# A change to a kernel

A Trainium2 kernel in raw Bass. Each change is traced through the code before it is run; then its result is given, and at the end why.

## The inputs

From the reference program:

~~~python
D_MODEL = 1024
BATCH = 1
SEQ = 1024
DEPTH = 1
HEAD_DIM = 64
NSA_HEADS = 4
NSA_KV_HEADS = 1
NSA_GROUP = NSA_HEADS // NSA_KV_HEADS
CMP_BLOCK = 32
CMP_STRIDE = 16
SEL_BLOCK = 32
SEL_TOPK = 4
WINDOW = 512
FORCE_SCORE = 1.0e4
S5_WIDTH = 256
S5_GROUP = 16
S5_GROUPS = S5_WIDTH // S5_GROUP
S5_STATE = 64
SB_HEADS = 4
D_FF = 2048
CONV_WIDTH = 3
Q_BLOCK = 128
NORM_EPS = 1e-6
NEG_INF = -1e30
N_BRANCHES = 3
NSA_Q = NSA_HEADS * HEAD_DIM
NSA_KV = NSA_KV_HEADS * HEAD_DIM
SB_WIDTH = SB_HEADS * HEAD_DIM
OFF_NSA_Q = 0
OFF_CMP = OFF_NSA_Q + NSA_Q
OFF_SEL = OFF_CMP + 2 * NSA_KV
OFF_WIN = OFF_SEL + 2 * NSA_KV
OFF_NSA_G = OFF_WIN + 2 * NSA_KV
OFF_S5 = OFF_NSA_G + NSA_HEADS * 3
OFF_SB = OFF_S5 + S5_WIDTH
OFF_MG = OFF_SB + 3 * SB_WIDTH
IN_COLS = OFF_MG + N_BRANCHES * D_MODEL
kernel_name = 'hybrid_nsa_s5_stickbreak_convffn'
~~~

The reference program's inputs, by name, type and shape:

~~~text
x: float32 [1, 1024, 1024]
norm_mix: float32 [1, 1024]
w_in: float32 [1, 1024, 4748]
nsa_q_gain: float32 [1, 64]
nsa_k_gain: float32 [1, 3, 64]
cmp_pe: float32 [1, 32, 64]
cmp_wk: float32 [1, 1, 32, 64, 64]
cmp_wv: float32 [1, 1, 32, 64, 64]
s5_a_re: float32 [1, 16, 64]
s5_a_im: float32 [1, 16, 64]
s5_log_dt: float32 [1, 16]
s5_b_re: float32 [1, 16, 64, 16]
s5_b_im: float32 [1, 16, 64, 16]
s5_c_re: float32 [1, 16, 16, 64]
s5_c_im: float32 [1, 16, 16, 64]
s5_d: float32 [1, 16, 16]
s5_w_glu: float32 [1, 256, 256]
w_br_nsa: float32 [1, 256, 1024]
w_br_s5: float32 [1, 256, 1024]
w_br_sb: float32 [1, 256, 1024]
w_out: float32 [1, 1024, 1024]
norm_ffn: float32 [1, 1024]
w_up: float32 [1, 1024, 4096]
conv_w: float32 [1, 3, 4096]
conv_b: float32 [1, 4096]
w_down: float32 [1, 2048, 1024]
~~~

## The kernel

This version passes the check below. Parts that the changes do not touch are left out, as marked.

~~~python
from contextlib import ExitStack
import concourse.bass as bass
from concourse import mybir
F32 = mybir.dt.float32
F32R = mybir.dt.float32r
BF16 = mybir.dt.bfloat16
I32 = mybir.dt.int32
ALU = mybir.AluOpType
ACT = mybir.ActivationFunctionType
AX = mybir.AxisListType
P = 128
D = 1024
L = 1024
KC = D // P
TB = L // P
HALF = 512
HD = 64
NH = 4
# ... lines 19 to 27 left out
SCALE = HD ** -0.5
# ... lines 29 to 57 left out
def program(nc, x, norm_mix, w_in, nsa_q_gain, nsa_k_gain, cmp_pe, cmp_wk, cmp_wv,
# ... lines 59 to 61 left out
    with ctx:
# ... lines 63 to 66 left out
        ps = ctx.enter_context(nc.psum_tensor("ps", [P, 8, HALF], F32))
# ... lines 68 to 84 left out
        gain1 = sb("gain1", [P, KC])
# ... lines 86 to 114 left out
        uT = arena2[:, :].rearrange("p (a n) -> p a n", a=2)
        s5w = merged[:, :, :].rearrange("p a n -> p (a n)")
        u_chunk = s5w[:, 0:2048].rearrange("p (g s c) -> p g s c", g=16, s=8)
        y_chunk = s5w[:, 0:2048].rearrange("p (s g c) -> p s g c", s=8, g=16)
        u_grp = s5w[:, 2048:4096].rearrange("p (g j) -> p g j", g=16)
        toep = s5w[:, 4096:6144].rearrange("p (g n) -> p g n", g=16)
        w_in_st = s5w[:, 6144:8192].rearrange("p (r i n) -> p r i n", r=2, i=8)
# ... lines 122 to 124 left out
        e_pow = [work0[:, 1024 * r:1024 * (r + 1)].rearrange("p (i m c) -> p i m c", i=8, m=8) for r in range(2)]
# ... lines 126 to 134 left out
        b_bar = [a3(1024, 128), a3(1152, 128)]
        c_own = [a3(1280, 128), a3(1408, 128)]
        p_rev = [a3(1536 + 64 * i, 64).rearrange("p (i m) -> p i m", i=8) for i in range(2)]
        p_nat = [a3(1664 + 64 * i, 64).rearrange("p (i m) -> p i m", i=8) for i in range(2)]
        g_lag = a3(1792, 256)
        tab = [a3(2048 + 1024 * r, 1024).rearrange("p (i j) -> p i j", i=8) for r in range(2)]
        btmp = [a3(2048 + 128 * i, 128) for i in range(4)]
        craw = [a3(2560, 128), a3(2688, 128)]
        braw = [a3(2816, 128), a3(2944, 128)]
        def sm(i, n=8):
            return small[:, 8 * i:8 * i + n]
        def er(k, ri):
            return small[:, 352 + 80 * ri + 8 * k:360 + 80 * ri + 8 * k]
# ... lines 148 to 151 left out
        qS = arena1[:, 0:2048].rearrange("p (a n) -> p a n", a=2)
        kS = arena1[:, 2048:4096].rearrange("p (a n) -> p a n", a=2)
        vS = arena1[:, 4096:6144].rearrange("p (a n) -> p a n", a=8)
# ... lines 155 to 160 left out
        for g, (h, q) in enumerate(UNITS):
# ... lines 162 to 166 left out
        UNIT_END = {c: g for c, (g, *rest) in enumerate(STEPS) if c == NS - 1 or STEPS[c + 1][0] != g}
# ... lines 168 to 205 left out
        def S(name):
            if name not in sems:
                sems[name] = sem(name)
            return sems[name]
# ... lines 210 to 225 left out
        def prod_before(p):
            return prod_after[p - 1] if p else 0
        landed, per_slot = [], [0, 0]
        for p, (kind, arg) in enumerate(PANELS):
# ... lines 230 to 237 left out
        last_of = {(n, br): c for c, (n, br, kb) in enumerate(BLOCKS)}
# ... lines 239 to 248 left out
        for k, op in enumerate(max_units(0)):
# ... lines 250 to 252 left out
        for n in range(TB):
            nb = len(blocks("win", n)) + len(blocks("sel", n))
            mx = max_units(n + 1) if n + 1 < TB else []
            for i in range(nb):
# ... lines 257 to 268 left out
                for k, op in enumerate(now[2:]):
# ... lines 270 to 284 left out
                eng.wait_ge(S("y_ready"), 8 * (d // 8 + 1))
            else:
                eng.wait_ge(S("dn_used"), d + 1 - d // 8)
        @block.sync
        def _(eng):
# ... lines 290 to 299 stand in the diff
                load(gain2[:, :], norm_ffn[0].rearrange("(c p) -> p c", p=P))
                load(qgain[:, :], nsa_q_gain[0:1, :].broadcast_to((P, HD)))
                load(kgain[:, :, :].rearrange("p a b -> p (a b)"),
                     nsa_k_gain[0:1].rearrange("o a b -> o (a b)").broadcast_to((P, 3 * HD)))
                for b in range(2):
                    load(peT[64 * b:64 * b + 64, :], cmp_pe[0].rearrange("l d -> d l"))
# ... lines 306 to 311 stand in the diff
                dst = raw[:, p % 2, :]
                landing = S(f"w_in{p % 2}")
                if kind == "col":
                    eng.dma_start(dst[:, 0:1024].rearrange("p (k n) -> p k n", k=KC),
                                  w_in[0, :, arg:arg + P].rearrange("(k p) n -> p k n", p=P)).then_inc(landing, 16)
                elif kind == "row":
                    c0, i = arg
                    eng.dma_start(dst[:, 0:1024].rearrange("p (k n) -> p k n", k=4),
                                  w_in[0, i * 512:(i + 1) * 512, c0:c0 + 256].rearrange("(k p) n -> p k n", p=P)
                                  ).then_inc(landing, 16)
                elif kind == "gates":
                    eng.dma_start(dst[:, 0:96].rearrange("p (k n) -> p k n", k=KC),
                                  w_in[0, :, arg:arg + 12].rearrange("(k p) n -> p k n", p=P)).then_inc(landing, 16)
                elif kind == "merge":
                    b, j = arg
                    c0 = OFF_MG + b * D + j * P
                    eng.dma_start(dst[:, 0:1024].rearrange("p (k n) -> p k n", k=KC),
                                  w_in[0, :, c0:c0 + P].rearrange("(k p) n -> p k n", p=P)).then_inc(landing, 16)
                    eng.dma_start(dst[:, 1024:1280].rearrange("p (k n) -> p k n", k=2),
                                  w_mix[b][0, :, j * P:(j + 1) * P].rearrange("(k p) n -> p k n", p=P)
                                  ).then_inc(landing, 16)
                else:
                    g, i = arg
# ... lines 335 to 342 stand in the diff
                    eng.wait_ge(S("lag_read"), 1)
                    for m in range(S5_CHUNK):
                        eng.dma_start(lag_dram[:, :, S5_CHUNK - 1 - m, :],
                                      g_lag[16 * m:16 * m + 16, :].rearrange("p (g x) -> p g x", g=16)
                                      ).then_inc(S("lag_out"), 16)
# ... lines 348 to 354 left out
                if p == 9:
                    eng.wait_ge(S("s5_y_ps"), 4)
                    load(wglu.rearrange("p (k n) -> p k n", k=2), s5_w_glu[0].rearrange("(k p) n -> p k n", p=P), "wglu_in")
# ... lines 358 to 361 left out
                if p == P_OUT + 1:
                    eng.wait_ge(S("mT_lo"), KC)
# ... lines 364 to 367 left out
            def load_up(j, k):
                eng.dma_start(raw[:, k, 0:1024].rearrange("p (k n) -> p k n", k=KC),
# ... lines 370 to 405 left out
        def _(eng):
# ... lines 407 to 422 left out
            def split(p, n, s_in, v_in, s_hi, s_lo):
                eng.wait_ge(s_in, v_in)
                eng.tensor_tensor(wh[:, p, 0:n], raw[:, p, 0:n], zero1[:, 0:1].broadcast_to((P, n)),
                                  ALU.add).then_inc(s_hi[0], 1)
                eng.wait_ge(*s_hi)
                eng.tensor_tensor(wl[:, p, 0:n], raw[:, p, 0:n], wh[:, p, 0:n].bitcast(F32),
                                  ALU.subtract).then_inc(s_lo, 1)
            def split_panel(p):
                if p >= 2:
                    eng.wait_ge(S("prod"), prod_after[p - 2] + (p == 2))
# ... lines 433 to 495 left out
            for k in range(2):
                eng.wait_ge(S("prod"), prod_after[NP - 2 + k])
# ... lines 498 to 506 left out
                    dn_consumed(eng, d - 2)
                split(d % 2, 1024, S(f"dn_in{d % 2}"), 16 * (d // 2 + 1), (S("dn_hi"), d + 1), S("dn_split"))
        @block.tensor
        def _(eng):
            mm = eng.matmul
            def mm3(out_, ah, al, bh, bl, first, last):
# ... lines 513 to 521 stand in the diff
                    elif tag == "n2":
                        eng.wait_ge(S("x2_part"), TB + g + 1)
                    for k in range(4):
                        t = 4 * hf + k
                        eng.wait_ge(S(tag + "xn"), t + 1)
                        ins = eng.transpose(ps[:, n_bank(g), k * P:(k + 1) * P],
                                            xn[t % 6][:, c * P:(c + 1) * P], ident[:, :])
# ... lines 529 to 539 stand in the diff
                    ins.then_inc(S("prod"), 1)
            def row_panels(p, bank_free):
                for i in range(2):
                    panel_ready(p + i)
                    s = (p + i) % 2
                    for b in range(4):
                        if i == 0:
                            bank_free(b)
                        for r in range(2):
                            tb = 2 * b + r
                            for k in range(4):
                                kc = 4 * i + k
                                t = slice(tb * P, (tb + 1) * P)
                                w = slice(k * 256, (k + 1) * 256)
                                ins = mm3(ps[:, b, r * 256:(r + 1) * 256], hTh[:, kc, t], hTl[:, kc, t],
                                          wh[:, s, w], wl[:, s, w], kc == 0 and r == 0, kc == KC - 1)
                        if i == 1:
                            ins.then_inc(S("prod"), 1)
                    if i == 0:
                        ins.then_inc(S("prod"), 1)
            def merge_piece(q, piece):
# ... lines 561 to 563 left out
                if piece < 2:
                    panel_ready(p)
# ... lines 566 to 569 left out
                    col_half(p, piece, b0 + piece)
# ... lines 571 to 573 left out
            def branch_half(q, hf):
# ... lines 575 to 580 left out
                elif q == 16:
# ... lines 582 to 585 left out
                for k in range(2):
                    w = slice(1024 + k * P, 1024 + (k + 1) * P)
                    t = slice(hf * HALF, (hf + 1) * HALF)
                    ins = mm3(ps[:, b0 + 2 + hf, :], wh[:, s, w], wl[:, s, w], br_h[:, k, t], br_l[:, k, t],
                              k == 0, k == 1)
                ins.then_inc(S("prod"), 1)
            def c_transposes():
                eng.wait_ge(S("cpack_ready"), 1)
                for k in range(4):
# ... lines 595 to 608 stand in the diff
                    m = 2 * p + hf
                    eng.wait_ge(S("main_free"), max(4, m - 3))
# ... lines 611 to 618 stand in the diff
                                 cT[ri][:, 32 * i:32 * i + 32], start=i == 0 and ri == 0, stop=ri == 1,
# ... lines 620 to 627 stand in the diff
                                            ident[:, :])
# ... lines 629 to 636 stand in the diff
            def grp_transposes():
                eng.wait_ge(S("uc_read"), 4)
                for b in range(4):
                    for k in range(4):
                        ins = eng.transpose(ps[:, 4 + b, k * P:(k + 1) * P],
# ... lines 642 to 648 stand in the diff
                            i = 4 * hf + k
                            for g2 in range(2):
                                ins = mm(ps[64 * g2:64 * g2 + 64, 4 + 2 * hf + ri, k * P:(k + 1) * P],
                                         w_in_st[:, ri, i, 64 * g2:64 * g2 + 64], u_grp[:, 2 * i + g2, :],
                                         start=k == 0, stop=True, skip_group_check=True)
                    ins.then_inc(S("v_ps"), 1)
            def s5_outputs():
# ... lines 656 to 658 left out
                for b in range(4):
                    for k in range(4):
                        g = 2 * (b // 2 * 4 + k) + b % 2
                        mm(ps[:, 4 + b, k * P:(k + 1) * P], u_grp[:, g, :], toep[:, g, :], start=k == 0, stop=False,
                           skip_group_check=True)
                for hf in range(2):
                    eng.wait_ge(S("x_ready"), hf + 1)
                    for k in range(4):
                        i = 4 * hf + k
                        for ri in range(2):
                            for g2 in range(2):
                                r = slice(64 * g2, 64 * g2 + 64)
                                ins = mm(ps[:, 4 + 2 * hf + g2, k * P:(k + 1) * P], x_st[ri][r, i, :],
                                         c_pow[ri][r, i, :, :].rearrange("p m c -> p (m c)"),
                                         start=False, stop=ri == 1, skip_group_check=True)
                                if k == 3 and ri == 1:
# ... lines 675 to 683 left out
            def glu():
                eng.wait_ge(S("wglu_in"), 16)
                for k in range(4):
                    oc, hf = k // 2, k % 2
                    eng.wait_ge(S("yg_ready"), 2)
                    for kc in range(2):
                        ins = mm(ps[:, 4 + k, :], wglu[:, kc * 256 + oc * P:kc * 256 + (oc + 1) * P],
# ... lines 691 to 703 stand in the diff
            def sb_z(c):
                g, h, n, kb, nb, first = STEPS[c]
                r = slice(64 * (h % 2), 64 * (h % 2) + 64)
                if c >= 2:
                    eng.wait_ge(S("keep_done"), c - 1)
                diag = kb + nb == n + 1
                ins = mm(ps[:, c % 2, c_left(c):HALF], qS[r, h // 2, n * P:(n + 1) * P],
                         kS[r, h // 2, kb * P:(kb + nb) * P], start=True, stop=not diag, skip_group_check=True)
                if diag:
                    ins = mm(ps[:, c % 2, HALF - P:HALF], ident16[:, :], strict_mask[:, :], start=False, stop=True,
# ... lines 714 to 722 left out
            def sb_pv(c):
# ... lines 724 to 727 left out
                for i in range(nb):
                    t = c_left(c) + i * P
                    ins = mm(ps[64 * (h % 2):64 * (h % 2) + 64, 3, n % 4 * P:(n % 4 + 1) * P],
                             vS[:, kb + i, h * HD:(h + 1) * HD], wT[c % 2][:, t:t + P],
                             start=i == 0 and (kb > 0 or n < 4), stop=i == nb - 1 and kb == 0, skip_group_check=True)
                ins.then_inc(S("pv_done"), 1)
            def sb_fill(q, k):
                p = merge_panel(q)
                if k < 8:
                    hf = k // 4
                    if k == 0:
                        panel_ready(p)
# ... lines 740 to 744 left out
                    col_half(p, hf, 4 + hf, k % 4)
# ... lines 746 to 748 left out
            eng.wait_ge(S("main_free"), 16)
# ... lines 750 to 767 left out
            panel_ready(p)
            for hf in range(2):
                eng.wait_ge(S("keep_done"), NS)
                col_half(p, hf, hf)
            def q_bank(b):
                if b < 2:
                    eng.wait_ge(S("main_free"), 17 + b)
# ... lines 775 to 777 left out
            row_panels(p + 3, lambda b: eng.wait_ge(S("main_free"), 19 + b))
            panel_ready(p + 5)
            for hf in range(2):
                eng.wait_ge(S("main_free"), 23 + hf)
                for kc in range(KC):
                    w = slice(kc * 12, kc * 12 + 12)
                    t = slice(hf * HALF, (hf + 1) * HALF)
                    ins = mm3(ps[0:12, hf, :], wh[:, (p + 5) % 2, w], wl[:, (p + 5) % 2, w],
                              hTh[:, kc, t], hTl[:, kc, t], kc == 0, kc == KC - 1)
                ins.then_inc(S("prod"), 1)
# ... lines 788 to 803 left out
            for b in range(2):
                r = slice(64 * b, 64 * b + 64)
                if b == 0:
                    eng.wait_ge(S("gates_ready"), 1)
                else:
                    eng.wait_ge(S("main_free"), 24)
                for l in range(32):
                    ins = mm(ps[0:N_CMP, b, 0:HD], cmp_in[r, l, :], cmp_w[r, l, :], start=l == 0, stop=l == 31)
                ins.then_inc(S("cmp_done"), 1)
            eng.wait_ge(S("kcmp_normed"), 1)
            eng.wait_ge(S("main_free"), 25)
            eng.transpose(ps[0:HD, 2, 0:N_CMP], kcn, ident[0:N_CMP, 0:N_CMP]
                          ).then_inc(S("kcmpT_ps"), 1)
            def fill(k):
                q, r = 6 + k // 10, k % 10
                p = merge_panel(q)
                if r < 8:
                    hf = r // 4
                    if r == 0:
                        panel_ready(p)
# ... lines 824 to 828 left out
                    col_half(p, hf, hf, r % 4)
# ... lines 830 to 837 left out
                for k in range(2):
                    w = slice(1024 + k * P, 1024 + (k + 1) * P)
                    t = slice(hf * HALF, (hf + 1) * HALF)
                    ins = mm3(ps[:, 2 if q >= 8 else 2 + hf, :], wh[:, p % 2, w], wl[:, p % 2, w], br_h[:, k, t], br_l[:, k, t],
                              k == 0, k == 1)
                ins.then_inc(S("prod"), 1)
# ... lines 844 to 848 left out
            def x_free(i):
                if i < 2:
                    eng.wait_ge(S("cs_read"), 2)
                elif i - 2 in (4, 9):
# ... lines 853 to 857 left out
            for op in PLAN:
# ... lines 859 to 861 left out
                elif kind == "q":
# ... lines 863 to 907 left out
                elif kind == "max":
                    br, h, gr = op[2:]
                    kb = blocks(br, n)
                    part = kb[4 * gr:4 * gr + 4]
# ... lines 912 to 917 left out
                    w = len(part) * P
                    edge, diag = br == "win" and part[0] == n - 4, part[-1] == n
                    ins = mm(ps[:, 6, 0:w], qT[0:rows, n, h, :], kT[0:rows, part[0] * P:part[0] * P + w],
                             start=True, stop=not (edge or diag), skip_group_check=True)
                    if edge:
                        ins = mm(ps[:, 6, 0:P], ident16[:, :], edge_mask[:, :], start=False, stop=True,
                                 skip_group_check=True)
                    if diag:
                        ins = mm(ps[:, 6, w - P:w], ident16[:, :], diag_mask[:, :], start=False, stop=True,
                                 skip_group_check=True)
                    ins.then_inc(S("t6_fill"), 1)
                elif kind == "stat":
# ... lines 930 to 932 left out
                    for h in range(NH):
                        ins = mm(ps[64:96, 6, h * P:(h + 1) * P], stat[n % 2][:, h, :], ident[:, :],
                                 start=True, stop=True, skip_group_check=True)
                    ins.then_inc(S("t6_fill"), 1)
                elif kind == "st":
# ... lines 938 to 947 left out
                    ins = mm(ps[:, 4 + n % 2, :], kT[0:rows, kb * P:(kb + 1) * P],
                             qT[0:rows, m, :, :].rearrange("p h q -> p (h q)"), start=True, stop=mask is None,
                             skip_group_check=True)
                    if mask is not None:
                        for h in range(NH):
                            ins = mm(ps[:, 4 + n % 2, h * P:(h + 1) * P], ident16[:, :], mask[:, :],
                                     start=False, stop=True, skip_group_check=True)
                    ins.then_inc(S("st_fill"), 1)
                elif kind == "pv":
# ... lines 957 to 967 left out
                    for h in range(NH):
                        ins = mm(ps[:, 7 if v % 2 else 3, h * 65:(h + 1) * 65], wn[n % 4][:, h * P:(h + 1) * P],
# ... lines 970 to 972 left out
                elif kind == "o":
# ... lines 974 to 981 left out
            for g in range(2):
                for i in range(4):
                    p = P_OUT + 4 * g + i
                    s = p % 2
                    panel_ready(p)
                    for tb in range(TB):
                        if i == 0:
                            if g:
                                eng.wait_ge(S("x2_part"), tb + 1)
                            elif tb < 2:
                                eng.wait_ge(S("th_done"), 47 + tb)
                            elif tb < 4:
# ... lines 994 to 998 left out
                        for k in range(2):
                            kc = 2 * i + k
                            eng.wait_ge(S("mT_lo"), kc + 1)
                            t = slice(tb * P, (tb + 1) * P)
                            w = slice(k * HALF, (k + 1) * HALF)
                            ins = mm3(ps[:, tb, :], hTh[:, kc, t], hTl[:, kc, t], wh[:, s, w], wl[:, s, w],
                                      kc == 0, kc == KC - 1)
                        if i == 3:
                            ins.then_inc(S("prod"), 1)
                    if i < 3:
                        ins.then_inc(S("prod"), 1)
            norm_transposes("n2", 0)
            norm_transposes("n2", 1)
            def up_pair(jj, u, peeled):
                for k in range(2):
# ... lines 1014 to 1016 left out
                    for hf in range(2):
                        if peeled:
                            eng.wait_ge(S("n2lo"), 16 if u or hf or k else 12)
                        for kc in range(KC):
                            w = slice(kc * P, (kc + 1) * P)
                            t = slice(hf * HALF, (hf + 1) * HALF)
                            ins = mm3(ps[:, 4 * u + 2 * k + hf, :], wh[:, k, w], wl[:, k, w],
                                      hTh[:, kc, t], hTl[:, kc, t], kc == 0, kc == KC - 1)
# ... lines 1025 to 1030 left out
            for d in range(16):
                g, i = d // 8, d % 8
                eng.wait_ge(S("dn_split"), d + 1)
                for tb in range(TB):
# ... lines 1035 to 1039 left out
                    for k in range(2):
# ... lines 1041 to 1043 left out
                        t = slice(tb * P, (tb + 1) * P)
                        w = slice(k * HALF, (k + 1) * HALF)
# ... lines 1046 to 1052 left out
        def _(eng):
# ... lines 1054 to 1058 left out
            def norm_tiles(tag, source_ready, t0, t1):
                for tb in range(t0, t1 + 1):
                    if tb < t1:
                        source_ready(tb)
                        if tb >= 6:
                            eng.wait_ge(S(tag + "ps"), 8)
                        eng.activation(xn[tb % 6], merged[:, tb, :], ACT.Square,
                                       accum_out=rowss[:, 0, tb:tb + 1]).then_inc(S(tag + "ss"), 1)
                    if tb > t0:
                        eng.wait_ge(S(tag + "ms"), tb)
                        eng.activation(rowss[:, 1, tb - 1:tb], rowss[:, 1, tb - 1:tb], ACT.Sqrt
                                       ).then_inc(S(tag + "rt"), 1)
            def norm_high(tag, gain, hf):
                for g in range(hf * KC, hf * KC + KC):
                    c = g % KC
# ... lines 1074 to 1135 stand in the diff
                p = merge_panel(q)
                th = th_s5 if q < 7 else th_nsa
                eng.wait_ge(S("prod"), prod_before(p) + hf + 1)
                if 1 <= q <= 8:
                    eng.wait_ge(S("br_read"), 2 * (q - 1) + hf + 1)
                elif q > 8:
                    eng.wait_ge(S("merge_done"), 2 * (q - 9) + hf + 1)
                eng.activation(th[:, hf * HALF:(hf + 1) * HALF], ps[:, hf + (4 if q < 6 else 0), :], ACT.Tanh, scale=0.5
                               ).then_inc(S("th_done"), 1)
            def sb_sigmoids(c):
# ... lines 1146 to 1152 left out
                eng.activation(keep[c % 2][:, c_left(c):HALF], z, ACT.Sigmoid, scale=-1.0).then_inc(S("keep_done"), 1)
            def sb_wT(c):
# ... lines 1155 to 1157 left out
                eng.activation(wT[c % 2][:, c_left(c):HALF], ps[:, 2, c_left(c):HALF], ACT.Copy
                               ).then_inc(S("wT_read"), 1)
            eng.wait_ge(S("x_ready"), 2)
# ... lines 1161 to 1178 left out
            eng.wait_ge(S("prod"), prod_after[P_NSAPROJ + 5])
# ... lines 1180 to 1187 left out
            for op in PLAN:
# ... lines 1189 to 1191 left out
                elif kind == "q" and n % 2:
                    eng.wait_ge(S("q_ps"), n + 1)
                    eng.wait_ge(S("cmp_done"), 2)
                    eng.activation(qT[0:HD, n, :, :].rearrange("p h q -> p (h q)"), ps[0:HD, 4 + n % 4, :], ACT.Copy
                                   ).then_inc(S("q_odd"), 1)
                elif kind == "half":
# ... lines 1198 to 1200 left out
                elif kind == "pc":
# ... lines 1202 to 1205 left out
                    eng.activation(pcT[n % 2][0:N_CMP, :], ps[0:N_CMP, 4 + i % 2, :], ACT.Copy
                                   ).then_inc(S("pcT_read"), 1)
                elif kind == "stat":
                    eng.wait_ge(S("t6_fill"), t6[op] + 1)
                    eng.activation(qT[64:96, n, :, :].rearrange("p h q -> p (h q)"), ps[64:96, 6, :], ACT.Copy
                                   ).then_inc(S("stat_read"), 1)
                elif kind == "st":
# ... lines 1213 to 1221 left out
            eng.wait_ge(S("prod"), prod_after[P_OUT - 1])
            for j in range(KC):
                eng.wait_ge(S("merge_done"), 16 + 2 * j + 2)
                eng.activation(hTh[:, j, :], merged[:, j, :], ACT.Copy, scale=0.5).then_inc(S("mT_hi"), 1)
            x2_ready = lambda tb: eng.wait_ge(S("x2_part"), TB + tb + 1)
            norm_tiles("n2", x2_ready, 0, 6)
            norm_high("n2", gain2, 0)
            norm_tiles("n2", x2_ready, 6, TB)
            norm_high("n2", gain2, 1)
            def conv_first(j, jj, u, k, peeled):
# ... lines 1232 to 1234 left out
                eng.activation(conv[:, u, k, :], ps[:, 4 * u + 2 * k:4 * u + 2 * k + 2, :].rearrange("p a b -> p (a b)"),
                               ACT.Identity, bias=convb[:, bass.ds(j + 16 * k, 1)],
                               scale=convw[:, 2, bass.ds(j + 16 * k, 1)]).then_inc(S("tap2"), 1)
# ... lines 1238 to 1249 left out
            for cg in range(32):
# ... lines 1251 to 1257 left out
                eng.activation(hTh[:, cg % 8, :], act[:, cg % 16, :], ACT.Copy).then_inc(S("dn_hi_x"), 1)
        @block.vector
        def _(eng):
# ... lines 1261 to 1266 left out
            def over(ap, shape):
                return ap.broadcast_to(shape)
            def norm_tiles(tag, t0, t1, before=lambda tb: None):
                for tb in range(t0, t1 + 1):
                    if tb < t1:
                        before(tb)
                        eng.wait_ge(S(tag + "ss"), tb + 1)
                        ts(rowss[:, 1, tb:tb + 1], rowss[:, 0, tb:tb + 1], 1.0 / D, EPS, ALU.mult, ALU.add
                           ).then_inc(S(tag + "ms"), 1)
                    if tb > t0:
                        t = tb - 1
                        eng.wait_ge(S(tag + "rt"), t + 1)
                        then(eng.reciprocal(rowss[:, 2, t:t + 1], rowss[:, 1, t:t + 1]))
                        ts(xn[t % 6], merged[:, t, :], rowss[:, 2, t:t + 1], None, ALU.mult
                           ).then_inc(S(tag + "xn"), 1)
            def norm_low(tag, gain, hf):
                for g in range(hf * KC, hf * KC + KC):
                    c = g % KC
                    t = slice(hf * HALF, (hf + 1) * HALF)
                    eng.wait_ge(S(tag + "hi"), g + 1)
                    stt(hTl[:, c, t], ps[:, n_bank(g), :], gain[:, c:c + 1], hTh[:, c, t].bitcast(F32),
                        ALU.mult, ALU.subtract).then_inc(S(tag + "lo"), 1)
            def split_mixT(after):
                eng.wait_ge(S("prod"), after)
                for k in range(2):
# ... lines 1292 to 1297 stand in the diff
            tt(sm(5), sm(4), sm(0), ALU.mult)
            then(tt(sm(6), sm(4), sm(1), ALU.mult))
            then(ts(sm(7), sm(6), 1.0 / TWO_PI, MAGIC, ALU.mult, ALU.add))
            ts(row_mask[:, 1:2], row_mask[:, 0:1], -1.0, 1.0, ALU.mult, ALU.add)
            then(ts(sm(7), sm(7), MAGIC, None, ALU.subtract))
            for part in (PI_A, PI_B, PI_C):
                then(stt(sm(6), sm(7), -part, sm(6), ALU.mult, ALU.add))
# ... lines 1305 to 1331 left out
            then(tt(sm(25), sm(25), sm(26), ALU.subtract))
# ... lines 1333 to 1337 left out
            for t, b, k in ((0, 0, kr), (1, 1, ki), (2, 1, kr), (3, 0, ki)):
                ins = tt(v3(btmp[t]), v3(braw[b]), k, ALU.mult)
            then(ins)
            tt(b_bar[0], btmp[0], btmp[1], ALU.subtract)
            tt(b_bar[1], btmp[2], btmp[3], ALU.add)
            for ri in range(2):
                for g in range(2):
                    for m in range(2):
# ... lines 1346 to 1371 stand in the diff
                tt(dst[0], t1, t0, ALU.subtract)
                then(stt(dst[1], src[0], 2.0, src[1], ALU.mult, ALU.mult))
            def times(dst, src, by, temps):
                tt(temps[0], src[0], by[0], ALU.mult)
                tt(temps[1], src[1], by[1], ALU.mult)
                tt(temps[2], src[0], by[1], ALU.mult)
                then(tt(temps[3], src[1], by[0], ALU.mult))
                tt(dst[0], temps[0], temps[1], ALU.subtract)
                then(tt(dst[1], temps[2], temps[3], ALU.add))
# ... lines 1381 to 1384 left out
            eng.memset(p_rev[0][:, :, 7:8], 1.0)
            eng.memset(p_rev[1][:, :, 7:8], 0.0)
            then(tt(mag8, sm(16), sm(16), ALU.mult))
            then(tt(mag8, mag8, mag8, ALU.mult))
            for ri in range(2):
                o = a_pow[0][ri].unsqueeze(2)
                eng.tensor_copy(p_rev[ri][:, :, 6:7], o)
                eng.tensor_copy(p_nat[ri][:, :, 0:1], o)
# ... lines 1393 to 1395 left out
            times([x[:, :, 4:6] for x in p_rev], [x[:, :, 6:8] for x in p_rev], by8(a_pow[1], 2), t3(2))
            times([x[:, :, 0:4] for x in p_rev], [x[:, :, 4:8] for x in p_rev], by8(a_pow[2], 4), t3(4))
# ... lines 1398 to 1400 left out
            def powers(dst, pw, v, signs):
                full = (P, 8, 8, 16)
                t = [x.rearrange("p (i m c) -> p i m c", i=8, m=8) for x in mt]
                pb = [over(x.unsqueeze(3), full) for x in pw]
                vb = [over(x.rearrange("p (i c) -> p i c", i=8).unsqueeze(2), full) for x in v]
                for k in range(2):
                    tt(t[0], pb[0], vb[k], ALU.mult)
                    then(tt(t[1], pb[1], vb[1 - k], ALU.mult))
                    ins = tt(dst[k], t[0], t[1], signs[k])
# ... lines 1410 to 1421 stand in the diff
                    r = slice(64 * g, 64 * g + 64)
                    eng.tensor_copy(c_own[ri][r].rearrange("p (i c) -> p i c", c=16),
                                    cT[ri][r].rearrange("p (i g c) -> p i g c", g=2, c=16)[:, :, g, :])
            for k in range(9):
                tt(sm(25), er(k, 1), er(k, 1), ALU.mult)
                then(tt(sm(26), er(k, 0), er(k, 0), ALU.mult))
                tt(er(k + 1, 0), sm(26), sm(25), ALU.subtract)
                then(stt(er(k + 1, 1), er(k, 0), 2.0, er(k, 1), ALU.mult, ALU.mult))
            eng.wait_ge(S("e_ready"), 1)
# ... lines 1431 to 1436 left out
            powers(c_pow, p_nat, c_own, (ALU.add, ALU.subtract)).then_inc(S("c_pow"), 1)
            eng.wait_ge(S("c_pow"), 1)
            def chunk_states(hf):
# ... lines 1440 to 1448 left out
                then(tt(tm[2], tm[2], tm[3], ALU.subtract))
                for k in range(4):
                    for ri in range(2):
                        ins = eng.tensor_tensor_scan(tm[1 + 2 * ri][:, k * P:(k + 1) * P],
                                                     over(mag8[:, 4 * hf + k:4 * hf + k + 1], (P, P)),
                                                     tm[2 * ri][:, k * P:(k + 1) * P], 0.0, ALU.mult, ALU.add)
# ... lines 1455 to 1463 left out
                tt(x_re[:, :, 1:P], v[0], v[2], ALU.subtract)
                tt(x_im[:, :, 1:P], v[1], v[3], ALU.add).then_inc(S("x_ready"), 1)
                eng.wait_ge(S("x_ready"), hf + 1)
# ... lines 1467 to 1474 left out
            def y_skip():
                for b in range(4):
                    m, s0 = b // 2, b % 2 * 4
                    eng.wait_ge(S("yT_ps"), b + 1)
                    t = [x[:, m, :].rearrange("p (j s) -> p j s", s=S5_CHUNK)[:, :, s0:s0 + 4] for x in (uT, mixT)]
                    stt(t[1], t[0], sm(3)[:, m:m + 1], ps[:, 4 + b, :].rearrange("p (s j) -> p j s", s=4),
                        ALU.mult, ALU.add).then_inc(S("y_read"), 1)
            def s5_glu():
                for k in range(4):
                    oc, hf = k // 2, k % 2
                    t = slice(hf * HALF, (hf + 1) * HALF)
# ... lines 1486 to 1488 left out
                    ins = tt(br_l[:, oc, t], gl[k], br_h[:, oc, t].bitcast(F32), ALU.subtract)
                    if hf:
                        ins.then_inc(S("br_ready"), 1)
                then(eng.tensor_copy(mixT[:, 0, 0:HALF], qS[:, 0, 0:HALF]))
            def merge(q, halves=(0, 1)):
                p = merge_panel(q)
                th = th_s5 if q < 7 else th_nsa
                for hf in halves:
                    t = slice(hf * HALF, (hf + 1) * HALF)
                    bank = 2 if 8 <= q < 16 else 6 + hf if q < 6 else 2 + hf
                    eng.wait_ge(S("th_done"), 2 * q + hf + 1)
                    eng.wait_ge(S("prod"), prod_before(p) + hf + 3)
                    dst = merged[:, q % 8, t] if q < 8 else th[:, t]
                    stt(dst, th[:, t], 1.0, ps[:, bank, :], ALU.add, ALU.mult).then_inc(S("br_read"), 1)
# ... lines 1503 to 1519 left out
            def sb_o(g):
                h, q = UNITS[g]
                r = slice(64 * (h % 2), 64 * (h % 2) + 64)
                dst = qS if g < 2 else mixT
                eng.tensor_copy(dst[r, h // 2, q * HALF:(q + 1) * HALF], ps[r, 3, :]).then_inc(S("o_read"), 1)
# ... lines 1525 to 1542 left out
            for m in range(16, 26):
                p = P_NSAPROJ
                evac(m, [prod_before(p) + m - 15, prod_before(p + 2) + m - 17, prod_before(p + 4) + m - 21]
                     [0 if m < 18 else 1 if m < 22 else 2])
                if m == 17:
                    eng.wait_ge(S("const_in"), 16 * 9)
                    eng.wait_ge(S("main_free"), 18)
# ... lines 1550 to 1558 left out
            eng.wait_ge(S("main_free"), 26)
# ... lines 1560 to 1567 left out
            then(ts(small[:, 96:128], small[:, 96:128], SCALE, None, ALU.mult))
# ... lines 1569 to 1577 left out
            for b in range(4):
                eng.wait_ge(S("kT_ps"), b + 1)
                dst = kselT if b < 2 else kwinT
                eng.tensor_copy(dst[0:HD, (b % 2) * HALF:(b % 2 + 1) * HALF], ps[0:HD, 4 + b, :]
# ... lines 1582 to 1637 left out
            def head_max(op):
# ... lines 1639 to 1642 left out
                dst = stat[n % 2][:, h, 1 + b:2 + b] if n < 4 else pmax[:, gr, h, b:b + 1]
                eng.tensor_reduce(dst, ps[:, 6, 0:w], AX.X, ALU.max, negate=True).then_inc(S("t6_read"), 1)
# ... lines 1645 to 1648 left out
            def branch_out(n, br):
                v = 2 * n + (br == "sel")
                src = ps[:, 7 if v % 2 else 3, 0:4 * 65].rearrange("p (h d) -> p h d", h=NH)
# ... lines 1652 to 1697 left out
            eng.wait_ge(S("prod"), prod_after[P_SBMERGE + 7])
            for k in range(2):
                src = oacc.rearrange("p n (c q) -> p c n q", c=2)[:, k]
                dst = [b[:, k, :].rearrange("p (n q) -> p n q", n=TB) for b in (br_h, br_l)]
                then(eng.tensor_copy(dst[0], src))
                tt(dst[1], src, dst[0].bitcast(F32), ALU.subtract).then_inc(S("br_ready"), 1)
# ... lines 1704 to 1710 left out
            def x2_part(g, tb):
                eng.wait_ge(S("prod"), prod_before(P_OUT + 4 * g + 3) + tb + 1)
# ... lines 1713 to 1722 left out
            def taps(jj, u, k):
                j = 2 * jj + u
                buf = conv[:, u, k, :]
                src = ps[:, 4 * u + 2 * k:4 * u + 2 * k + 2, :].rearrange("p a b -> p (a b)")
# ... lines 1727 to 1778 left out
~~~

## The check

Each version is built for the chip and then run in the instruction-level simulator with its race detector on. The run must end, and the outputs must be finite and agree with the reference within bounds. A version can fail by a data race, a semaphore race, a deadlock, NaN or inf, wrong values, a read of memory that it has not written, or a refusal by the build. The simulator fills memory that was never written with NaN and refuses most reads of bytes that still belong to an earlier tile.

## Change 1, to the kernel above

~~~diff
--- before.py
+++ after.py
@@ -290,10 +290,10 @@
             def load_x(tiles):
                 for t in tiles:
                     eng.dma_start(merged[:, t, :], x[0, t * P:(t + 1) * P, :]).then_inc(S(f"x_in{t}"), 16)
-            load_x(range(4))
             load_gain = eng.dma_start(gain1[:, :], norm_mix[0].rearrange("(c p) -> p c", p=P),
                                       allow_slow_non_contiguous=True)
             load_gain.then_inc(S("gain_in"), 16)
+            load_x(range(4))
             def load(dst, src, name="const_in"):
                 eng.dma_start(dst, src, allow_slow_non_contiguous=True).then_inc(S(name), 16)
             def load_constants():
@@ -306,6 +306,19 @@
                 for k in range(3):
                     load(convw[:, k, :], conv_w[0, k].rearrange("(c p) -> p c", p=P))
                 load(convb[:, :], conv_b[0].rearrange("(c p) -> p c", p=P))
+            def load_s5():
+                s5col = lambda a: a[0].rearrange("(i g) p -> (g p) i", g=2)
+                dt_v = s5_log_dt[0].rearrange("(i g o) -> g i o", g=2, o=1)
+                for g in range(2):
+                    load(sm(2)[64 * g:64 * g + 64].rearrange("p (i o) -> p i o", o=1),
+                         dt_v[g:g + 1].broadcast_to((64, 8, 1)), "s5_in")
+                load(sm(0), s5col(s5_a_re), "s5_in")
+                load(sm(1), s5col(s5_a_im), "s5_in")
+                load(sm(3, 2), s5_d[0].rearrange("(m a) c -> (a c) m", m=2), "s5_in")
+                for ri, b in enumerate((s5_b_re, s5_b_im)):
+                    load(braw[ri].rearrange("p (i c) -> p i c", c=16), b[0].rearrange("(i g) p c -> (g p) i c", g=2), "s5_in")
+                for ri, c in enumerate((s5_c_re, s5_c_im)):
+                    load(craw[ri].rearrange("p (m s) -> p m s", m=2), c[0].rearrange("(m a) c s -> (a c) m s", m=2), "s5_in")
             for p, (kind, arg) in enumerate(PANELS):
                 if p >= 2:
                     eng.wait_ge(S("w_split"), p - 1)
@@ -335,8 +348,10 @@
                     eng.dma_start(dst[:, 0:1024].rearrange("p (k n) -> p k n", k=2),
                                   w_out[0, i * 256:(i + 1) * 256, g * HALF:(g + 1) * HALF]
                                   .rearrange("(k p) n -> p k n", p=P)).then_inc(landing, 16)
+                if p == 0:
+                    load_x(range(4, TB))
                 if p == 1:
-                    load_x(range(4, TB))
+                    load_s5()
                 if p == 3:
                     load_constants()
                 if p == 6:
@@ -513,9 +528,9 @@
                 mm(out_, ah, bh, start=first, stop=False, skip_group_check=True)
                 mm(out_, ah, bl, start=False, stop=False, skip_group_check=True)
                 return mm(out_, al, bh, start=False, stop=last, skip_group_check=True)
-            def norm_transposes(tag, hf):
+            def norm_transposes(tag, hf, groups=range(KC)):
                 eng.wait_ge(S("ident_ready"), 1)
-                for c in range(KC):
+                for c in groups:
                     g = hf * KC + c
                     if g >= 8:
                         eng.wait_ge(S(tag + "lo"), g - 3)
@@ -529,11 +544,13 @@
                     ins.then_inc(S(tag + "ps"), 1)
             def panel_ready(p):
                 eng.wait_ge(S("w_split"), p + 1)
-            def col_half(p, hf, bank, part=None):
+            def col_half(p, hf, bank, part=None, low=None):
                 s = p % 2
                 for kc in range(KC) if part is None else (2 * part, 2 * part + 1):
                     w = slice(kc * P, (kc + 1) * P)
                     t = slice(hf * HALF, (hf + 1) * HALF)
+                    if low is not None:
+                        eng.wait_ge(S("n1lo"), low + kc + 1)
                     ins = mm3(ps[:, bank, :], wh[:, s, w], wl[:, s, w], hTh[:, kc, t], hTl[:, kc, t],
                               kc == 0, kc == KC - 1)
                 if part in (None, 3):
@@ -595,14 +612,15 @@
                     ins = eng.transpose(ps[:, 4, k * P:(k + 1) * P], cpack[k // 2][:, (k % 2) * P:(k % 2 + 1) * P],
                                         ident[:, :])
                 ins.then_inc(S("cT_ps"), 1)
-            for hf in range(2):
-                norm_transposes("n1", hf)
-                eng.wait_ge(S("n1lo"), 8 * hf + 8)
-                for p in range(2):
-                    if hf == 0:
-                        panel_ready(p)
-                    col_half(p, hf, 2 * p + hf)
-            c_transposes()
+            norm_transposes("n1", 0)
+            panel_ready(0)
+            col_half(0, 0, 0, low=0)
+            norm_transposes("n1", 1, range(4))
+            panel_ready(1)
+            col_half(1, 0, 2)
+            norm_transposes("n1", 1, range(4, KC))
+            col_half(0, 1, 1, low=8)
+            col_half(1, 1, 3)
             def proj(p):
                 panel_ready(p)
                 for hf in range(2):
@@ -611,8 +629,7 @@
                     col_half(p, hf, m % 4)
             def lag_kernels():
                 eng.wait_ge(S("e_ready"), 1)
-                eng.wait_ge(S("cT_read"), 2)
-                eng.wait_ge(S("main_free"), 4)
+                eng.wait_ge(S("main_free"), 10)
                 for i in range(8):
                     for ri in range(2):
                         ins = mm(ps[:, 2, 32 * i:32 * i + 32], e_pow[ri][:, i, :, :].rearrange("p m c -> p (m c)"),
@@ -620,8 +637,8 @@
                                  skip_group_check=True)
                 ins.then_inc(S("lag_ps"), 1)
             def w_transposes():
-                eng.wait_ge(S("cT_read"), 2)
                 for b in range(4):
+                    eng.wait_ge(S("ug_read"), b + 1)
                     for k in range(4):
                         ins = eng.transpose(ps[:, 4 + b, k * P:(k + 1) * P],
                                             e_pow[b // 2][:, b % 2 * 4 + k, :, :].rearrange("p m c -> p (m c)"),
@@ -629,8 +646,9 @@
                     ins.then_inc(S("wst_ps"), 1)
             def u_transposes():
                 uS = uT.rearrange("p a (j s) -> p a s j", s=S5_CHUNK)
+                eng.wait_ge(S("main_free"), 4)
+                eng.wait_ge(S("cT_read"), 2)
                 for b in range(4):
-                    eng.wait_ge(S("wst_read"), b + 1)
                     for k in range(4):
                         ins = eng.transpose(ps[:, 4 + b, k * P:(k + 1) * P], uS[:, k % 2, 2 * b + k // 2, :], ident[:, :])
                     ins.then_inc(S("uc_ps"), 1)
@@ -642,7 +660,7 @@
                                             u_chunk[:, 4 * b + k, :, :].rearrange("p s c -> p (s c)"), ident[:, :])
                     ins.then_inc(S("ug_ps"), 1)
             def chunk_inputs():
-                eng.wait_ge(S("ug_read"), 4)
+                eng.wait_ge(S("wst_read"), 4)
                 for hf in range(2):
                     for ri in range(2):
                         for k in range(4):
@@ -691,13 +709,13 @@
                                  mixT[:, kc, hf * HALF:(hf + 1) * HALF], start=kc == 0, stop=kc == 1)
                     ins.then_inc(S("glu_ps"), 1)
             proj(2)
+            c_transposes()
+            u_transposes()
+            proj(3)
+            grp_transposes()
+            proj(4)
             lag_kernels()
             w_transposes()
-            eng.wait_ge(S("lag_read"), 1)
-            proj(3)
-            u_transposes()
-            proj(4)
-            grp_transposes()
             proj(5)
             chunk_inputs()
             row_panels(6, lambda b: eng.wait_ge(S("main_free"), 9 + b))
@@ -1074,62 +1092,53 @@
                     eng.wait_ge(S(tag + "ps"), g + 1)
                     eng.activation(hTh[:, c, hf * HALF:(hf + 1) * HALF], ps[:, n_bank(g), :], ACT.Copy,
                                    scale=gain[:, c:c + 1]).then_inc(S(tag + "hi"), 1)
-            def load(dst, src):
-                eng.dma_start(dst, src, allow_slow_non_contiguous=True).then_inc(S("s5_in"), 16)
-            s5col = lambda a: a[0].rearrange("(i g) p -> (g p) i", g=2)
-            dt_v = s5_log_dt[0].rearrange("(i g o) -> g i o", g=2, o=1)
-            for g in range(2):
-                load(sm(2)[64 * g:64 * g + 64].rearrange("p (i o) -> p i o", o=1),
-                     dt_v[g:g + 1].broadcast_to((64, 8, 1)))
-            load(sm(0), s5col(s5_a_re))
-            load(sm(1), s5col(s5_a_im))
-            load(sm(3, 2), s5_d[0].rearrange("(m a) c -> (a c) m", m=2))
-            for ri, b in enumerate((s5_b_re, s5_b_im)):
-                load(braw[ri].rearrange("p (i c) -> p i c", c=16), b[0].rearrange("(i g) p c -> (g p) i c", g=2))
-            for ri, c in enumerate((s5_c_re, s5_c_im)):
-                load(craw[ri].rearrange("p (m s) -> p m s", m=2), c[0].rearrange("(m a) c s -> (a c) m s", m=2))
+            x_ready = lambda tb: eng.wait_ge(S(f"x_in{tb}"), 16)
+            norm_tiles("n1", x_ready, 0, 4)
+            eng.wait_ge(S("gain_in"), 16)
+            norm_high("n1", gain1, 0)
+            norm_tiles("n1", x_ready, 4, TB)
+            norm_high("n1", gain1, 1)
+            def evac(m):
+                t = slice(m % 2 * HALF, (m % 2 + 1) * HALF)
+                if m < 4:
+                    dst = uT[:, m // 2, t]
+                elif m < 12:
+                    dst = (qS if m < 8 else kS)[:, m // 2 % 2, t]
+                else:
+                    dst = vS[:, 2 * (m - 12):2 * (m - 12) + 2, :].rearrange("p a b -> p (a b)")
+                eng.wait_ge(S("prod"), [1, 3, 2, 4][m] if m < 4 else m + 1 if m < 12 else prod_before(7) + m - 11)
+                eng.activation(dst, ps[:, m % 4, :], ACT.Copy, scale=SCALE if 4 <= m < 8 else 1.0).then_inc(S("main_free"), 1)
+            evac(0)
+            evac(2)
+            evac(1)
+            evac(3)
             eng.wait_ge(S("s5_in"), 16 * 9)
             eng.activation(sm(4), sm(2), ACT.Exp).then_inc(S("s5_dt"), 1)
             eng.wait_ge(S("s5_angles"), 1)
             eng.activation(sm(14), sm(5), ACT.Tanh, scale=0.5).then_inc(S("s5_tanh"), 1)
             eng.activation(sm(12), sm(8), ACT.Sin)
             eng.activation(sm(13), sm(9), ACT.Sin).then_inc(S("s5_sin"), 1)
-            x_ready = lambda tb: eng.wait_ge(S(f"x_in{tb}"), 16)
-            norm_tiles("n1", x_ready, 0, 6)
-            eng.wait_ge(S("gain_in"), 16)
-            norm_high("n1", gain1, 0)
-            norm_tiles("n1", x_ready, 6, TB)
-            norm_high("n1", gain1, 1)
-            def evac(m):
-                t = slice(m % 2 * HALF, (m % 2 + 1) * HALF)
-                if m < 12:
-                    dst = (qS if m < 8 else kS)[:, m // 2 % 2, t]
-                else:
-                    dst = vS[:, 2 * (m - 12):2 * (m - 12) + 2, :].rearrange("p a b -> p (a b)")
-                eng.wait_ge(S("prod"), m + 1 if m < 12 else prod_before(7) + m - 11)
-                eng.activation(dst, ps[:, m % 4, :], ACT.Copy, scale=SCALE if m < 8 else 1.0).then_inc(S("main_free"), 1)
-            eng.wait_ge(S("main_free"), 4)
             evac(4)
             evac(5)
+            for b in range(4):
+                eng.wait_ge(S("uc_ps"), b + 1)
+                eng.activation(u_chunk[:, :, 2 * b:2 * b + 2, :].rearrange("p g s c -> p s g c"),
+                               ps[:, 4 + b, :].rearrange("p (s g c) -> p s g c", s=2, g=16), ACT.Copy
+                               ).then_inc(S("uc_read"), 1)
+            evac(6)
+            evac(7)
+            for b in range(4):
+                eng.wait_ge(S("ug_ps"), b + 1)
+                eng.activation(u_grp[:, 4 * b:4 * b + 4, :].rearrange("p g j -> p (g j)"), ps[:, 4 + b, :], ACT.Copy
+                               ).then_inc(S("ug_read"), 1)
+            evac(8)
+            evac(9)
             eng.wait_ge(S("lag_ps"), 1)
             eng.activation(g_lag, ps[:, 2, 0:256], ACT.Copy).then_inc(S("lag_read"), 1)
             for b in range(4):
                 eng.wait_ge(S("wst_ps"), b + 1)
                 eng.activation(w_in_st[:, b // 2, b % 2 * 4:b % 2 * 4 + 4, :].rearrange("p i n -> p (i n)"),
                                ps[:, 4 + b, :], ACT.Copy).then_inc(S("wst_read"), 1)
-            evac(6)
-            evac(7)
-            for b in range(4):
-                eng.wait_ge(S("uc_ps"), b + 1)
-                eng.activation(u_chunk[:, :, 2 * b:2 * b + 2, :].rearrange("p g s c -> p s g c"),
-                               ps[:, 4 + b, :].rearrange("p (s g c) -> p s g c", s=2, g=16), ACT.Copy
-                               ).then_inc(S("uc_read"), 1)
-            evac(8)
-            evac(9)
-            for b in range(4):
-                eng.wait_ge(S("ug_ps"), b + 1)
-                eng.activation(u_grp[:, 4 * b:4 * b + 4, :].rearrange("p g j -> p (g j)"), ps[:, 4 + b, :], ACT.Copy
-                               ).then_inc(S("ug_read"), 1)
             for m in range(10, 16):
                 evac(m)
             def merge_gate(q, hf):
@@ -1292,6 +1301,10 @@
                     then(eng.tensor_copy(br_h[:, k, :], mixT[:, k, :]))
                     tt(br_l[:, k, :], mixT[:, k, :], br_h[:, k, :].bitcast(F32), ALU.subtract
                        ).then_inc(S("br_ready"), 1)
+            norm_tiles("n1", 0, 4)
+            norm_low("n1", gain1, 0)
+            norm_tiles("n1", 4, TB)
+            norm_low("n1", gain1, 1)
             eng.wait_ge(S("s5_dt"), 1)
             eng.wait_ge(S("row_even"), 1)
             eng.tensor_reduce(row_mask[:, 0:1], row_even, AX.X, ALU.add)
@@ -1346,26 +1359,18 @@
                         ins = ts(cpack[ri][:, m * P + g * 64:m * P + g * 64 + 64], craw[ri][:, m * 64:m * 64 + 64],
                                  row_mask[:, g:g + 1], None, ALU.mult)
             ins.then_inc(S("cpack_ready"), 1)
-            norm_tiles("n1", 0, 6)
-            norm_low("n1", gain1, 0)
-            norm_tiles("n1", 6, TB)
             def evac(m, value):
                 eng.wait_ge(S("prod"), value)
                 hf = m % 2
                 t = slice(hf * HALF, (hf + 1) * HALF)
                 src = ps[:, m % 4, :]
-                if m < 4:
-                    ins = eng.tensor_copy(uT[:, m // 2, t], src)
-                elif m < 18:
+                if m < 18:
                     ins = eng.tensor_copy(kvcT[:, t], src)
                 else:
                     b = (m - 18) % 4
                     dst = q_tok if m < 22 else kv_tok
                     ins = eng.tensor_copy(dst[:, 2 * b:2 * b + 2, :].rearrange("p a b -> p (a b)"), ps[:, b, :])
                 ins.then_inc(S("main_free"), 1)
-            norm_low("n1", gain1, 1)
-            evac(0, 1)
-            evac(2, 2)
             def square(dst, src, t0, t1):
                 tt(t0, src[1], src[1], ALU.mult)
                 then(tt(t1, src[0], src[0], ALU.mult))
@@ -1410,12 +1415,10 @@
                     if k == 0:
                         then(ins)
                 return ins
-            powers(e_pow, p_rev, b_bar, (ALU.subtract, ALU.add)).then_inc(S("e_ready"), 1)
-            evac(1, 3)
-            evac(3, 4)
             eng.wait_ge(S("cT_ps"), 1)
             eng.tensor_copy(cT[0], ps[:, 4, 0:256]).then_inc(S("cT_read"), 1)
             ts(cT[1], ps[:, 4, 256:512], -1.0, None, ALU.mult).then_inc(S("cT_read"), 1)
+            powers(e_pow, p_rev, b_bar, (ALU.subtract, ALU.add)).then_inc(S("e_ready"), 1)
             eng.wait_ge(S("cT_read"), 2)
             for ri in range(2):
                 for g in range(2):
~~~

### Trace

1. The hunks, in diff order.
 - Sync: `gain1` is loaded before `x` tiles 0..3. A new `load_s5` carries the nine S5 loads (`s5_in`) after panel 1, and `load_x(range(4, TB))` moves to after panel 0.
 - PE helpers: `norm_transposes` gains `groups`. `col_half` gains `low`, a wait on `n1lo` per `kc`.
 - PE opening: transposes and half panels are interleaved over banks 0..7 with `prod` 1..4, and `c_transposes` is moved out.
 - `lag_kernels` waits `main_free` 10 and drops `cT_read`. `w_transposes` waits `ug_read`, `u_transposes` waits `main_free` 4 and `cT_read`, and `chunk_inputs` waits `wst_read`.
 - PE schedule: new order of the S5 work around proj 2..5, and `eng.wait_ge(S("lag_read"), 1)` is removed.
 - ACT: the loads go, norm runs first in 0..4 and 4..8, `evac` takes m=0..3, and the u, group, lag and w copies are reordered.
 - DVE: norm moves ahead of the S5 setup, evacuation of m<4 is removed, and the `cT` copies come before `powers(e_pow, ...)`.

2. `s5_in` count. `load_s5` issues 2 `sm(2)` loads, then `sm(0)`, `sm(1)` and `sm(3, 2)`, then 2 `braw` and 2 `craw`: nine, giving 144. ACT waits `16 * 9` = 144. The Trainium skill's DMA page says only the full total of increments means all data has landed, and 144 is the full total. The sync queue reaches p=1 without any wait, since waits start at `if p >= 2`. Closed.

3. Do the norm tiles still recycle `xn` safely? ACT tiles 0..3 fill `xn[0..3]`, and the second call fills `xn[4]`, `xn[5]`. Tiles 6 and 7 wait `n1ps` 8, so all eight transposes of half 0 have read `xn[0]` and `xn[1]`. On DVE, `ss`, `ms` and `rt` run to 4, then 8, in matching order. `norm_low` half 0 needs `hi` 1..8, which ACT gives from `ps` 1..8, which PE gives from `xn` 4. No cycle.

4. PE opening, PSUM banks. The body of `n_bank` is left out. The wait `g - 3` for g>=8 fits banks 0..7 first, then 4..7 again. `col_half(0, 0, 0, low=0)` waits `n1lo` 1 before writing bank 0; DVE has then read group 0, after waiting `hi` 1 from ACT. At kc=7 it waits 8, so banks 4..7 and bank 2 are drained when g=8..11 and `col_half(1, 0, 2)` follow. Groups 12..15 wait `lo` 9..12. `col_half(0, 1, 1, low=8)` waits 9..16. Closed by those waits.

5. Do the new evacuations pair with `prod`? PE order is (0,h0)=1, (1,h0)=2, (0,h1)=3, (1,h1)=4. ACT's table `[1, 3, 2, 4][m]` gives m=0:1, m=2:2, m=1:3, m=3:4, and banks `m % 4` match 0, 2, 1, 3. `split_panel(2)` waits `prod_after[0] + 1`; panel 0 ends at `prod` 3, as in the old order. Closed.

6. Can ACT and DVE wait on each other? ACT does evac 0, 2, 1, 3 before `s5_dt`; these need `n1lo` 16, which DVE gives before its own `s5_dt` wait. PE's `c_transposes` needs `cpack_ready`, which DVE gives after `s5_sin`; ACT gives that with no PE wait after `prod` 4. DVE's `cT_ps` follows. No cycle.

7. Banks 4..7 in the new order. `c_transposes` uses bank 4 after `n1lo` 16. `u_transposes` waits `cT_read` 2, so bank 4 is free, and `main_free` 4, so `uT` is written. `grp_transposes` waits `uc_read` 4. `w_transposes` waits `ug_read` b+1 per bank. `chunk_inputs` waits `wst_read` 4, which on ACT comes after `ug_read`. Each writer waits for the last reader. Closed.

8. Banks 0..3 through the projections. `proj(p)` waits `max(4, m-3)` and writes bank m%4.
 - proj(2): m=4,5, banks 0,1, waits 4.
 - proj(3): m=6,7, banks 2,3, waits 4.
 - proj(4): m=8,9, banks 0,1, waits 5 and 6; those are evac 4 and 5.
 - `lag_kernels` waits `main_free` 10, so evac 6 (the seventh) has drained bank 2; it writes bank 2 columns 0:256 and posts `lag_ps`.

9. Next on PE are `w_transposes()` and `proj(5)`. proj(5) opens with m=10, bank 10 % 4 = 2, the bank that holds the lag product. The reader is ACT: `eng.wait_ge(S("lag_ps"), 1)` then `eng.activation(g_lag, ps[:, 2, 0:256], ACT.Copy ...).then_inc(S("lag_read"), 1)`. Does anything make m=10 wait for that read?
 - Its own wait is `main_free` 7. `lag_kernels` already saw 10, so it passes at once. ACT posts increment 11 only at evac(10), which itself needs this matmul's `prod`.
 - `w_transposes` waits `ug_read` 1..4; ACT posts all of these before evac 8 and 9, hence before the lag copy.
 - `chunk_inputs` waits `wst_read` 4, which would imply the lag copy, but it stands after proj(5).
 - `panel_ready(5)` waits `w_split` 6. Panel 5 is loaded on sync ahead of panel 6, after which sync itself waits `lag_read`; the printed `split_panel` lines wait on `prod`. Lines 433 to 495 are left out and show no other edge.
 - The old schedule had `eng.wait_ge(S("lag_read"), 1)` between the lag work and proj(3), whose m=6 used bank 2. That line is removed and no other takes its place.

10. So ACT's read of bank 2, partitions 0..127, and PE's `start` write of bank 2, all 512 columns, are unordered. Sixteen transposes stand between them in PE program order, but they give only time, no semaphore edge from ACT. The Trainium skill's PSUM page says the chip neither arbitrates nor stalls when two engines touch one bank and quadrant, and asks for a semaphore guard per bank.

11. Remaining places. `e_ready` precedes both `lag_kernels` and, through PE order, `w_transposes`. Sync's `lag_read` wait after panel 6 leaves panels 5 and 6 already issued, so proj(5) is not starved. `cT` is written before `lag_kernels` reads it: DVE posts `e_ready` after the `cT` copies, and PE waited `cT_read` 2 in `u_transposes`. `u_chunk` overwrites `merged` only after `prod` 4, hence after every normalised tile was read. Some alias definitions are left out.

12. Weighing. Waits, counts and matrix layouts close, and no cycle was found. One fault is left: bank 2 between the `g_lag` copy and proj(5)'s first half has no ordering line in the new order. It is unordered on every schedule, so a detector that follows semaphores should report it even where the transposes give the copy time to finish. The forecast is a data race on PSUM bank 2.

Verdict before the run: it fails with a data race (chance of passing: 7 in 100).

### Result

The version failed with a data race.

~~~text
PsumBankConflict: PSUM bank conflict (core 0): Activation READ(ps) and the earlier PE WRITE(ps) both use PSUM bank 2, partitions 0-31, and nothing orders them: the earlier instruction is PE instruction #376 and engine Activation is only synchronized with PE instructions through #356.
Prior Instruction I-1298 :  PE Matmult out=[dt.float32@ps_set+1024:[[4096, 128], [1, 512]]] in=[dt.float32r@hTh_set+1024:[[8192, 128], [1, 512]], dt.float32r@wh_set+1408:[[2560, 128], [1, 128]]] start_tensor_calc=False stop_tensor_calc=False tile_size=(128, 128) tile_position=(0, 0) 
Current Instruction I-7757 : ACT Activation wait:S[lag_ps]>=1 out=[dt.float32@arena3_set+1792:[[4112, 128], [1, 256]]] in=[dt.float32@ps_set+1024:[[4096, 128], [1, 256]], 0, 1, 0] func=ActivationFunctionType.Copy  update:S[lag_read]++1
~~~

## Trying a fix

Steps 9 and 10 found it. `ps_set+1024` is bank 2; #356 fits the last lag matmul, and sixteen transposes put #376 at `proj(5)`'s fourth matmul. The deleted `lag_read` wait is the fault; it is needed before `proj(5)`, the next bank 2 writer.

~~~diff
--- before.py
+++ after.py
@@ -717,4 +717,5 @@
             lag_kernels()
             w_transposes()
+            eng.wait_ge(S("lag_read"), 1)
             proj(5)
             chunk_inputs()
~~~

PE now holds every matmul of `proj(5)` until ACT has copied `g_lag` out of bank 2. ACT needs only `prod` through `proj(4)`, `ug_read` work and `lag_ps`, all issued before the wait, so no cycle arises. The new order around the projections stays. The remaining risk is a fault after the reported one, in the left-out users of `c_pow`, `toep` or the scan temporaries, whose timing against the moved transposes cannot be checked here. Chance of passing: 82 in 100.

The patched version passed the check.

The run confirms the cause and the added wait, not the smallest form of it; the patched version was not run on a chip. The patch cures the fault. Placing the wait before `w_transposes()` would also serve (not run). The forecast's "ACT needs only" is false: ACT first also waits for `s5_in`, `s5_angles` and `uc_ps`. Some DVE lines behind `s5_angles` and `lag_ps` are left out, so that no cycle arises rests in part on the patched run having ended.

## Why change 1 failed

The deciding rule is that two engines on one PSUM bank and quadrant need a semaphore between them; it is in the message and in the Trainium skill's PSUM page. Before the change, the deleted line protected the copy. A chip can be harmed too: the page reports error 1004 and wrong reads when two such accesses collide, and a kc=0 `start` that lands before the read overwrites the product (not run).

The trace in hindsight. The trace's forecast was right, and step 9 decided it. Step 4 rested on the left-out body of `n_bank`, and step 9 on the unprinted rest of `split_panel`; the message settles the second, since ACT and PE were indeed unordered, and the patched version keeps the first without complaint from the simulator. Step 10's remark that the transposes give only time holds: in the run the PE write came earlier than the read. Step 3's "all eight transposes" is a miscount: `n1ps` 8 stands for eight groups of four transposes, and the step's conclusion is unchanged.

To carry over. When work is reordered or a wait on a reader's semaphore is deleted, find the next writer of that PSUM bank and quadrant on another engine in the new order, and check that its own wait, or an earlier one on its engine, can be met only after the read.
